# A change to a kernel

A Trainium2 kernel in raw Bass for eight cores. Each change is traced through the code before it is run; then its result is given, and at the end why.

## The inputs

From the reference program:

~~~python
D_MODEL = 1024
BATCH = 8
SEQ = 4096
DEPTH = 4
HEAD_DIM = 64
ATTN_WIDTH = 3 * D_MODEL // 4
ATTN_HEADS = ATTN_WIDTH // HEAD_DIM
DILATED_GROUPS = ((128, 1), (512, 4), (2048, 16))
HEADS_PER_GROUP = ATTN_HEADS // len(DILATED_GROUPS)
ATTN_BLOCK = 128
ROT_DIM = HEAD_DIM // 4
ROPE_THETA = 500000.0
CONV_WIDTH = D_MODEL // 2
CONV_K = 3
SG_WIDTH = D_MODEL // 2
SG_CHUNK = 128
SG_GROUPS = 4
SG_GROUP_CH = SG_WIDTH // SG_GROUPS
N_BRANCH = 3
D_FF = 4 * D_MODEL
PLE_DIM = 256
RMS_EPS = 1e-6
LN_EPS = 1e-5
IN_WIDTH = 3 * ATTN_WIDTH + 3 * CONV_WIDTH + 2 * SG_WIDTH + N_BRANCH * D_MODEL
kernel_name = 'hybrid_gated_dilated_conv_sgu_trunk'
def setup_inputs(seed: int = 0) -> dict:
    key = jax.random.key(seed)
    ks = jax.random.split(key, 24)
    def nrm(k, shape, scale):
        return jax.random.normal(k, shape, dtype=jnp.float32) * scale
    def gain(k, shape):
        return 1.0 + 0.05 * jax.random.normal(k, shape, dtype=jnp.float32)
    x = nrm(ks[0], (BATCH, SEQ, D_MODEL), 1.0)
    p = nrm(ks[1], (DEPTH, BATCH, SEQ, PLE_DIM), 1.0)
    offsets = jax.random.randint(ks[2], (BATCH, 1), 0, 1024, dtype=jnp.int32)
    positions = offsets + jnp.arange(SEQ, dtype=jnp.int32)[None, :]
    return {
        'x': x,
        'p': p,
        'positions': positions,
        'norm_mix_g': gain(ks[3], (DEPTH, D_MODEL)),
        'w_in': nrm(ks[4], (DEPTH, D_MODEL, IN_WIDTH), D_MODEL ** -0.5),
        'conv_w': nrm(ks[5], (DEPTH, CONV_K, CONV_WIDTH), CONV_K ** -0.5),
        'sg_ln_g': gain(ks[6], (DEPTH, SG_WIDTH)),
        'sg_ln_b': nrm(ks[7], (DEPTH, SG_WIDTH), 0.02),
        'sg_w': nrm(ks[8], (DEPTH, SG_GROUPS, SG_CHUNK, SG_CHUNK), SG_CHUNK ** -0.5),
        'sg_b': gain(ks[9], (DEPTH, SG_GROUPS, SG_CHUNK)),
        'w_branch_a': nrm(ks[10], (DEPTH, ATTN_WIDTH, D_MODEL), ATTN_WIDTH ** -0.5),
        'w_branch_b': nrm(ks[11], (DEPTH, CONV_WIDTH, D_MODEL), CONV_WIDTH ** -0.5),
        'w_branch_c': nrm(ks[12], (DEPTH, SG_WIDTH, D_MODEL), SG_WIDTH ** -0.5),
        'w_out': nrm(ks[13], (DEPTH, D_MODEL, D_MODEL), 0.5 * D_MODEL ** -0.5),
        'norm_mlp_g': gain(ks[14], (DEPTH, D_MODEL)),
        'w_up': nrm(ks[15], (DEPTH, D_MODEL, D_FF), D_MODEL ** -0.5),
        'w_down': nrm(ks[16], (DEPTH, D_FF, D_MODEL), 0.5 * D_FF ** -0.5),
        'norm_ple_g': gain(ks[17], (DEPTH, D_MODEL)),
        'w_ple_gate': nrm(ks[18], (DEPTH, D_MODEL, D_MODEL), D_MODEL ** -0.5),
        'w_ple_proj': nrm(ks[19], (DEPTH, PLE_DIM, D_MODEL), 0.5 * PLE_DIM ** -0.5),
        'norm_final_g': gain(ks[20], (D_MODEL,)),
    }
~~~

## The kernel

This version passes the check below. Parts that the changes do not touch are left out, as marked.

~~~python
import math
from contextlib import ExitStack
import numpy as np
import concourse.bass as bass
import concourse.mybir as mybir
from concourse.bass_utils import run_bass_kernel_spmd
F32 = mybir.dt.float32
BF16 = mybir.dt.bfloat16
I32 = mybir.dt.int32
AF = mybir.ActivationFunctionType
ALU = mybir.AluOpType
S = 4096
D = 1024
T = 512
NT = S // T
NB = S // 128
KC = D // 128
NL = 4
INW = 7936
# ... lines 20 to 25 left out
C_X, C_B, C_C = 2304, 2816, 3328
C_SU, C_SV = 3840, 4352
C_G = 4864
# ... lines 29 to 31 left out
class Res:
    __slots__ = ("writers", "readers", "bw", "br", "part", "excl")
    def __init__(self):
        self.writers = {}
        self.readers = {}
        self.bw = {}
        self.br = {}
        self.part = False
        self.excl = False
def merge(dst, src):
    for k, v in src.items():
        if dst.get(k, 0) < v:
            dst[k] = v
class Prog:
    def __init__(self, nc):
        self.nc = nc
        self.streams = {e: [] for e in ENGS}
        self.count = {e: 0 for e in ENGS}
        self.seen = {e: {} for e in ENGS}
        self.semh = {}
        self.res = {}
        self.rr = {"sp": 0, "pool": 0}
        for i in range(NSP):
            self.count["d%d" % i] = 0
        for i in range(NPL):
            self.count["p%d" % i] = 0
    def R(self, *key):
        r = self.res.get(key)
        if r is None:
            r = self.res[key] = Res()
        return r
    def _deps(self, eng, reads, writes, parts, extra=None):
# ... lines 64 to 90 left out
        seen = self.seen[eng]
        st = self.streams[eng]
# ... lines 93 to 107 left out
    def op(self, eng, fn, reads=(), writes=(), parts=()):
# ... lines 109 to 113 left out
    def dma(self, out, in_, reads=(), writes=(), parts=(), q="sp", tr=False):
        n = NSP if q == "sp" else NPL
        i = self.rr[q]
        self.rr[q] = (i + 1) % n
        sem = ("d%d" if q == "sp" else "p%d") % i
        self._deps(q, reads, writes, parts, {sem: self.count[sem]})
        self.count[sem] += 16
        v = self.count[sem]
        if tr:
            self.streams[q].append(("o", lambda e, o=out, i_=in_: e.dma_start_transpose(out=o, in_=i_), sem, 16))
        else:
            self.streams[q].append(("o", lambda e, o=out, i_=in_: e.dma_start(out=o, in_=i_), sem, 16))
        self._mark(sem, v, reads, writes, parts)
    def drain(self):
        for e in ENGS:
            seen = self.seen[e]
# ... lines 130 to 135 left out
    def emit(self):
        nc = self.nc
        with ExitStack() as es:
# ... lines 139 to 150 left out
            def _(e):
                replay(e, "pe")
            @block.scalar
            def _(e):
                replay(e, "act")
            @block.vector
            def _(e):
                replay(e, "dve")
            @block.gpsimd
            def _(e):
                replay(e, "pool")
            @block.sync
            def _(e):
# ... lines 164 to 168 left out
class Mem:
    def __init__(self, nc, lo=16640, hi=229312):
        self.nc = nc
        self.free_ = [(lo, hi)]
        self.ghost = []
        self.n = 0
        self.low = hi - lo
    def tile(self, shape, dtype, name="t", top=False, r=None):
        esz = 2 if dtype == BF16 else 4
        n = esz * int(np.prod(shape[1:]))
        n = (n + 63) // 64 * 64
        order = range(len(self.free_) - 1, -1, -1) if top else range(len(self.free_))
        for i in order:
            a, b = self.free_[i]
            if b - a >= n:
                off = b - n if top else a
                new = (a, b - n) if top else (a + n, b)
                if new[1] > new[0]:
                    self.free_[i] = new
                else:
                    del self.free_[i]
                break
        else:
            assert False, ("SBUF full", name, n, self.free_)
        self.low = min(self.low, sum(b - a for a, b in self.free_))
        t = Tile()
        self.n += 1
        t.h = self.nc.alloc_sbuf_tensor_at("%s_%d" % (name, self.n), list(shape), dtype, offset=off)
        t.off, t.n = off, n
        t.r = r if r is not None else Res()
        keep = []
        for (a, b, res) in self.ghost:
            if a < off + n and off < b:
                for d in (res.writers, res.bw):
                    merge(t.r.writers, d)
                for d in (res.readers, res.br):
                    merge(t.r.readers, d)
                if a < off:
                    keep.append((a, off, res))
                if b > off + n:
                    keep.append((off + n, b, res))
            else:
                keep.append((a, b, res))
        self.ghost = keep
        return t
    def free(self, *ts):
        for t in ts:
            if isinstance(t, (list, tuple)):
                self.free(*t)
                continue
            if isinstance(t, Slots):
                self.free(*t.t)
                continue
            self.ghost.append((t.off, t.off + t.n, t.r))
            fr = sorted(self.free_ + [(t.off, t.off + t.n)])
            out = []
            for a, b in fr:
                if out and out[-1][1] == a:
                    out[-1] = (out[-1][0], b)
                else:
                    out.append((a, b))
            self.free_ = out
class Slots:
    def __init__(self, M, n, shape, dtype, name, top=False):
        self.t = [M.tile(shape, dtype, name, top) for _ in range(n)]
        self.i = -1
        self.n = n
    def next(self):
        self.i = (self.i + 1) % self.n
        return self.t[self.i]
def build_program(nl=NL):
    nc = bass.Bass("TRN2", target_bir_lowering=False)
    P = Prog(nc)
    M = Mem(nc)
# ... lines 243 to 249 left out
    w_in = din("w_in", [NL, D, INW])
    w_a = din("w_a", [NL, 768, D])
    w_b = din("w_b", [NL, 512, D])
    w_c = din("w_c", [NL, 512, D])
    w_out = din("w_out", [NL, D, D])
# ... lines 255 to 260 left out
    convw = din("convw", [128, NL, 4, 3])
    lngb = din("lngb", [128, NL, 2, 4])
    sgb = din("sgb", [NL, 1, 512])
    tril = din("tril", [128, 128])
    maskd = din("mask", [128, 128], I32)
# ... lines 266 to 270 left out
    gD = dscr("gD", [NT, 8, 128, 3, T], BF16)
    yD = dscr("yD", [NT, 128, 14, T], BF16)
    fD = dscr("fD", [NB, 128, 32, 128], BF16)
# ... lines 274 to 278 left out
    class Bank:
        def __init__(self, i):
            self.i = i
            self.r = PSR[i]
        def ap(self, a=0, b=512):
            o = (self.i % 2) * 512
            return PW[self.i // 2][:, o + a:o + b]
    rot = {}
    def bank(lo=0, hi=8):
        i = rot.get((lo, hi), lo)
        rot[(lo, hi)] = lo + (i + 1 - lo) % (hi - lo)
        return Bank(i)
# ... lines 291 to 294 left out
    def mm(outs, reads, writes):
        def fn(e):
            ins = None
            for (o, a, b, s0, s1) in outs:
                ins = e.matmul(o, lhsT=a, rhs=b, start=s0, stop=s1, skip_group_check=True)
            return ins
        P.op("pe", fn, reads=reads, writes=writes)
    def chain(o, pairs):
        n = len(pairs)
        return [(o, a, b, i == 0, i == n - 1) for i, (a, b) in enumerate(pairs)]
    def act(out_, in_, func, reads, writes=(), parts=(), scale=1.0, accum=None):
        if accum is None:
            P.op("act", lambda e: e.activation(out=out_, in_=in_, func=func, scale=scale), reads, writes, parts)
        else:
            P.op("act", lambda e: e.activation(out=out_, in_=in_, func=func, scale=scale, accum_out=accum), reads, writes, parts)
    def tt(eng, out_, a, b, op, reads, writes=(), parts=()):
        P.op(eng, lambda e: e.tensor_tensor(out=out_, in0=a, in1=b, op=op), reads, writes, parts)
    def ts(eng, out_, a, s1, op0, reads, writes=(), parts=(), s2=None, op1=None):
        if op1 is None:
# ... lines 314 to 316 left out
    def stt(out_, a, s, b, op0, op1, reads, writes=(), parts=()):
        P.op("dve", lambda e: e.scalar_tensor_tensor(out=out_, in0=a, scalar=s, in1=b, op0=op0, op1=op1), reads, writes, parts)
    X = M.tile([128, KC, S], BF16, "X")
    XR = [Res() for _ in range(NT)]
    onesb = M.tile([128, 128], BF16, "ones")
    maskb = M.tile([128, 128], I32, "mask")
    trilf = M.tile([128, 128], F32, "tril")
# ... lines 324 to 335 stand in the diff
        P.dma(dst[:, dk:dk + kn, dc:dc + cn], s3[:, k0:k0 + kn, c0:c0 + cn],
              **({"parts": [res]} if part else {"writes": [res]}), q="pool")
    def trig():
        pi = M.tile([128, 96], I32, "pi")
        iv = M.tile([128, 8], F32, "iv")
        pf = M.tile([128, 96], F32, "pf")
        ang = M.tile([128, 96, 8], F32, "ang")
# ... lines 343 to 346 left out
        P.dma(pi[:], pos, writes=[pi.r])
        P.dma(iv[:], invf, writes=[iv.r])
        P.op("dve", lambda e: e.tensor_copy(out=pf[:], in_=pi[:]), [pi.r], [pf.r])
        tt("dve", ang[:], pf[:].unsqueeze(2).broadcast_to([128, 96, 8]), iv[:].unsqueeze(1).broadcast_to([128, 96, 8]),
           ALU.mult, [pf.r, iv.r], [ang.r])
        c1 = 6.28125
        c2 = 2.0 * math.pi - 6.28125
        for which, (sk, sa) in enumerate(((0.0, 0.0), (0.25, 0.5 * math.pi))):
# ... lines 355 to 365 left out
    def gain_tile(i):
        g = M.tile([128, D], F32, "gain")
        P.dma(g[:], gains[i].broadcast_to([128, D]), writes=[g.r])
        return g
    class Norm:
        def __init__(self):
            self.junk = M.tile([128, D], BF16, "junk")
            self.st = Slots(M, 4, [128, 16], F32, "nst")
        def free(self):
            M.free(self.junk, self.st)
        def stats(self, h):
            st = self.st.next()
            act(self.junk[:], h[:], AF.Square, [h.r], [self.junk.r, st.r], scale=1.0 / 32.0, accum=st[:, 0:1])
            ts("pool", st[:, 1:2], st[:, 0:1], RMS_EPS, ALU.add, [st.r], [st.r])
            tt("pool", st[:, 2:3], st[:, 1:2], nhalf[:, 0:1], ALU.pow, [st.r, nhalf.r], [st.r])
            return st
        def apply(self, h, st, g, o):
            stt(o[:], h[:], st[:, 2:3], g[:], ALU.mult, ALU.mult, [h.r, st.r, g.r], [o.r])
    def to_x(blk, b):
        P.dma(X[:, :, b * 128:(b + 1) * 128], blk[:], reads=[blk.r], parts=[XR[b // 4]], tr=True)
# ... lines 386 to 405 stand in the diff
        bias = M.tile([128, 4, 128], F32, "sbias")
        P.dma(sgbs[:].rearrange("p a b -> p (a b)"), sgb[l].broadcast_to([128, 512]), writes=[sgbs.r])
        P.dma(wsf[:], sgwT[l].rearrange("g s t -> s g t"), writes=[wsf.r])
        tt("dve", wsb[:], wsf[:], trilf[:].unsqueeze(1).broadcast_to([128, 4, 128]), ALU.mult, [wsf.r, trilf.r], [wsb.r])
        uts = Slots(M, 2, [128, 4, T], BF16, "uT")
        gvs = Slots(M, 5, [128, 512], F32, "gv")
        vbs = Slots(M, 8, [128, 512], BF16, "vb")
        sts = Slots(M, 2, [128, 4, 16], F32, "sst")
        tts_ = Slots(M, 2, [128, 512], F32, "stt")
        ycs = Slots(M, 2, [128, 4, T], BF16, "yc")
        qks = Slots(M, 3, [128, 2, 512], BF16, "qk")
        vvs = Slots(M, 2, [128, 4, 256], BF16, "vv")
        ras = Slots(M, 2, [128, 8, 16], F32, "ra")
        rbs = Slots(M, 2, [128, 8, 16], F32, "rb")
        cur = {}
        def qkv(g, bi):
            dil = DILS[g]
            nb = NB // dil
            t0 = bi // nb + dil * 128 * (bi % nb)
            sl = slice(t0, t0 + dil * 127 + 1, dil)
            xr = [XR[t] for t in range(t0 // T, (t0 + dil * 127) // T + 1)]
            w = W.g[g]
            ps = bank()
            mm(chain(ps.ap(), [(X[:, kc, sl], w[:, kc, 0:512]) for kc in range(KC)]), [w.r] + xr, [ps.r])
            pv = bank()
            mm(chain(pv.ap(0, 256), [(X[:, kc, sl], w[:, kc, 512:768]) for kc in range(KC)]), [w.r] + xr, [pv.r])
# ... lines 432 to 449 left out
            if bi % 2 == 1:
                P.dma(qkD[g][(bi - 1) * 128:(bi + 1) * 128, :].rearrange("(b p) c -> p b c", p=128), qk[:],
                      reads=[qk.r], parts=[P.R("qkD", g)])
            if bi % 4 == 3:
                for cc in range(2):
                    P.dma(vD[g, cc].rearrange("p (b c) -> p b c", c=128)[:, bi - 3:bi + 1, :], vv[:, :, cc * 128:(cc + 1) * 128],
                          reads=[vv.r], parts=[P.R("vD", g, cc)])
        def spatial(t, ut, vb4):
            yc = ycs.next()
            for g in range(4):
                ps = bank()
                mm([(ps.ap(bb * 128, bb * 128 + 128), vb4[bb][:, g * 128:(g + 1) * 128], wsb[:, g, :], True, True) for bb in range(4)],
                   [wsb.r] + [v.r for v in vb4], [ps.r])
                tq = tts_.next()
                stt(tq[:].rearrange("p (b t) -> p b t", b=4), ps.ap().rearrange("p (b t) -> p b t", b=4), lnsb[:, l, 0, g:g + 1],
                    bias[:, g:g + 1, :].broadcast_to([128, 4, 128]), ALU.mult, ALU.add, [ps.r, bias.r, lnsb.r], [tq.r])
                tt("pool", yc[:, g, :], tq[:], ut[:, g, :], ALU.mult, [tq.r, ut.r], parts=[yc.r])
            P.dma(yD[t][:, 10:14, :], yc[:], reads=[yc.r], parts=[P.R("yD", t)])
        pend = None
        for t in range(NT):
# ... lines 470 to 488 stand in the diff
                b = 4 * t + bb
                ps = bank()
                mm(chain(ps.ap(), [(X[:, kc, b * 128:(b + 1) * 128], W.sv[:, kc, :]) for kc in range(KC)]), [W.sv.r, XR[t]], [ps.r])
                gv = gvs.next()
                act(gv[:], ps.ap(), AF.Gelu, [ps.r], [gv.r])
                P.op("dve", lambda e, st=st, gv=gv, bb=bb: e.bn_stats(out=st[:, bb, 0:6], in_=gv[:]), [gv.r], parts=[st.r])
                gv4.append(gv)
                qkv(0, b)
            for bb in range(4):
                P.op("dve", lambda e, st=st, bb=bb: e.bn_aggr(out=st[:, bb, 6:8], in_=st[:, bb, 0:6]), [st.r], [st.r])
            ts("pool", st[:, :, 8], st[:, :, 7], LN_EPS, ALU.add, [st.r], [st.r])
            tt("pool", st[:, :, 9], st[:, :, 8], nhalf[:], ALU.pow, [st.r, nhalf.r], [st.r])
            for bb in range(4):
# ... lines 502 to 575 stand in the diff
            ps = bank(4, 8)
            if kind == "g":
                w = need(("g", u[1]))
                c0, t = u[2] * 128, u[3]
            elif kind == "b":
                w = need(("b", u[1]))
                c0, t = 0, u[2]
            else:
                w = need(("xc", u[1]))
                c0, t = (0 if kind == "x" else 128), u[2]
            mm(chain(ps.ap(), [(w[:, kc, c0:c0 + 128], X[:, kc, t * T:(t + 1) * T]) for kc in range(KC)]), [w.r, XR[t]], [ps.r])
            if kind == "g":
                ch = u[1] * 2 + u[2]
                go = gos.next()
                act(go[:], ps.ap(), AF.Tanh, [ps.r], [go.r], scale=0.5)
                P.dma(gD[t, ch % 8, :, ch // 8, :], go[:], reads=[go.r], parts=[P.R("gD", t, ch % 8)])
            elif kind == "x":
                st["zx"] = zxs.next()
# ... lines 594 to 633 left out
        def qk_step(i, j, ctx):
# ... lines 635 to 637 left out
            last = (2 * j + 1) % nb == nb - 1
# ... lines 639 to 661 left out
        def pv_step(i, j, ctx):
# ... lines 663 to 690 left out
            sl = slice(j * 256, (j + 1) * 256)
# ... lines 692 to 695 left out
            elif g == 1:
                act(U1[:, sl], pu, AF.Copy, [ps.r], parts=[U1.r])
                t0 = j // 4 + 4 * 256 * (j % 4)
                dsl = Dn[:, t0:t0 + 4 * 255 + 1:4]
                tt("dve", dsl, pd, dsl, ALU.add, [ps.r, Dn.r], [Dn.r])
            else:
                rc = rcs.next()
                ya = yas.next()
                tt("dve", rc[:, 0, :], pd, Dn[:, sl], ALU.add, [ps.r, Dn.r], parts=[rc.r])
                P.op("dve", lambda e: e.reciprocal(out=rc[:, 1, :], in_=rc[:, 0, :]), [rc.r], [rc.r])
                tt("dve", ya[:, 0, :], pu, rc[:, 1, :], ALU.mult, [ps.r, rc.r], parts=[ya.r])
                for gi_, (Ug, d) in ((1, (U1, 4)), (2, (U2, 16))):
                    m = 256 // d
                    tt("dve", ya[:, gi_, :].rearrange("p (m r) -> p m r", r=d),
                       Ug[:].rearrange("p (r m) -> p m r", r=d)[:, j * m:(j + 1) * m, :],
                       rc[:, 1, :].rearrange("p (m r) -> p m r", r=d), ALU.mult, [Ug.r, rc.r], parts=[ya.r])
                P.dma(yD[j // 2].rearrange("p (g c) t -> p g c t", c=2)[:, 0:3, cc, (j % 2) * 256:(j % 2) * 256 + 256], ya[:],
# ... lines 713 to 719 stand in the diff
        si = 0
        for ui, u in enumerate(plan):
            while si < len(steps) and pos_[si] == ui:
                i, j = steps[si]
                if j == 0:
                    ctxs[i] = {}
                    aload(i)
                qk_step(i, j, ctxs[i])
                if j == 2:
                    aload(i + 1)
                if prev is not None:
                    pv_step(prev[0], prev[1], ctxs[prev[0]])
                prev = (i, j)
                si += 1
            unit(u)
            if si == len(steps) and prev is not None and ui > pos_[-1]:
# ... lines 736 to 743 stand in the diff
        for k0 in range(0, K // 128, step):
            w = M.tile([128, step, D], BF16, name, top)
# ... lines 746 to 778 stand in the diff
            if pend:
                h, st, b = pend.pop(0)
                c = csl.next()
                nrm.apply(h, st, g, c)
                to_x(c, b)
        def wout(b, mT):
            h = hq.pop(b)
            for half in range(2):
                ps = bank()
                bb = b % 4
                mm(chain(ps.ap(), [(mT[:, kc, bb * 128:(bb + 1) * 128], wo[kc // 2][:, kc % 2, half * 512:(half + 1) * 512]) for kc in range(KC)]),
                   [mT.r] + [w.r for w in wo], [ps.r])
                stt(h[:, half * 512:(half + 1) * 512], ps.ap(), 0.5, h[:, half * 512:(half + 1) * 512], ALU.mult, ALU.add,
                    [ps.r, h.r], [h.r])
            P.dma(hD[b * 128:(b + 1) * 128, :], h[:], reads=[h.r], writes=[P.R("hD", b)])
            st = nrm.stats(h)
            pend.append((h, st, b))
        mprev = None
        for t in range(NT + 1):
# ... lines 798 to 800 left out
            for oc in range(8):
                if t < NT:
                    i = t * 8 + oc
                    gt = gq.pop(0)
# ... lines 805 to 825 left out
            if t == NT - 1:
                M.free(ysl, gsl, prs, wa, wb_, wc_)
                up = UpW(l)
        while pend:
            fin()
        M.free(wo, msl, hsl, csl, g)
        nrm.free()
        return up
    class UpW:
        def __init__(self, l):
            self.l = l
            self.sl = Slots(M, 4, [128, KC, 256], BF16, "wup")
            self.got = []
            for _ in range(2):
                self.issue()
        def issue(self):
            i = len(self.got)
            if i < 16:
# ... lines 844 to 849 stand in the diff
        wd, wg, wp = [], [], []
        def resident(n):
            for _ in range(n):
                if len(wd) < 16:
                    w = M.tile([128, 2, D], BF16, "wd", True)
                    wload(w, w_down[l], 2 * len(wd), 2, 0, D, w.r, part=False)
                    wd.append(w)
                elif len(wg) < 4:
                    w = M.tile([128, 2, D], BF16, "wg", True)
                    wload(w, w_pg[l], 2 * len(wg), 2, 0, D, w.r, part=False)
                    wg.append(w)
                elif len(wp) < 1:
# ... lines 862 to 867 stand in the diff
        for n, (blk, t) in enumerate(seq):
            if blk > done:
                done = blk
                while len(up.got) <= min(15, blk + 2):
# ... lines 872 to 877 stand in the diff
                ps = bank()
                mm(chain(ps.ap(), [(w[:, kc, ci * 128:(ci + 1) * 128], X[:, kc, t * T:(t + 1) * T]) for kc in range(KC)]), [w.r, XR[t]], [ps.r])
                r_ = rsl.next()
                act(r_[:], ps.ap(), AF.Relu, [ps.r], [r_.r])
                tt("dve", f[:, ci, :], r_[:], r_[:], ALU.mult, [r_.r], parts=[f.r])
            for bb in range(4):
                b = 4 * t + bb
# ... lines 885 to 894 stand in the diff
        psl = Slots(M, 2, [128, 2, 128], BF16, "pb")
        ths = Slots(M, 1, [128, D], F32, "th")
        osl = Slots(M, 1, [128, D], F32 if last else BF16, "o")
# ... lines 898 to 917 stand in the diff
            for kp in range(16):
                if kp % 8 == 0:
                    f = fq.pop(0)
                    fload(2 * b + kp // 8 + 3)
                w = wd[kp]
                o = []
                for k2 in range(2):
                    kc = 2 * kp + k2
                    for half in range(2):
# ... lines 927 to 932 stand in the diff
            tt("dve", h[:], ps[:], h[:], ALU.add, pr + [h.r], [h.r])
            pb = psl.next()
            P.dma(pb[:], pT[l].rearrange("(c p) s -> p c s", p=128)[:, :, b * 128:(b + 1) * 128], writes=[pb.r], q="pool")
            st = nrm.stats(h)
            e = esl.next()
            nrm.apply(h, st, g1, e)
            eT = ets.next()
            P.dma(eT[:], e[:], reads=[e.r], writes=[eT.r], tr=True)
            ctx[b] = (h, eT, pb)
        def p_block(b):
            h, eT, pb = ctx.pop(b)
            ps, pr = pair()
            o = []
            for half in range(2):
                o += chain(ps[:, half * 512:(half + 1) * 512],
                           [(eT[:, kc, :], wg[kc // 2][:, kc % 2, half * 512:(half + 1) * 512]) for kc in range(KC)])
            mm(o, [eT.r] + [w.r for w in wg], pr)
            p2, pr2 = pair()
            o = []
            for half in range(2):
                o += chain(p2[:, half * 512:(half + 1) * 512],
                           [(pb[:, kc, :], wp[0][:, kc, half * 512:(half + 1) * 512]) for kc in range(2)])
            mm(o, [pb.r, wp[0].r], pr2)
            th = ths.next()
            act(th[:], ps[:], AF.Tanh, pr, [th.r], scale=0.5)
            stt(th[:], th[:], 1.0, p2[:], ALU.add, ALU.mult, [th.r] + pr2, [th.r])
            stt(h[:], th[:], 0.5, h[:], ALU.mult, ALU.add, [th.r, h.r], [h.r])
            st = nrm.stats(h)
            o_ = osl.next()
            nrm.apply(h, st, g2, o_)
            if last:
                P.dma(out[b * 128:(b + 1) * 128, :], o_[:], reads=[o_.r], writes=[P.R("out", b)])
            else:
                P.dma(hD[b * 128:(b + 1) * 128, :], h[:], reads=[h.r], writes=[P.R("hD", b)])
                to_x(o_, b)
        for b in range(NB):
# ... lines 969 to 1011 stand in the diff
def _consts():
    s = np.arange(128)[:, None]
    t = np.arange(128)[None, :]
    tril = (s <= t).astype(np.float32)
    cur = s <= t
    prev = s >= t
    m = np.where(np.concatenate([cur, prev], axis=1), 0xFFFF, 0).astype(np.uint16)
    mask = np.ascontiguousarray(m).view(np.int32)
    inv_freq = (np.float32(500000.0) ** (-(np.arange(0, 16, 2, dtype=np.float32) / np.float32(16)))).astype(np.float32)
    return tril, mask, np.ascontiguousarray(np.tile(inv_freq[None, :], (128, 1)))
def _order():
    cols = []
    for dil in DILS:
        nb = NB // dil
        for bi in range(NB):
            cols.append(bi // nb + dil * (128 * (bi % nb) + np.arange(128)))
    return np.stack(cols, axis=1)
_CACHE = {}
def _prep_shared(inp):
    f = lambda a: np.ascontiguousarray(np.asarray(a, dtype=np.float32))
    tril, mask, invf = _consts()
# ... lines 1033 to 1039 left out
    convw = np.ascontiguousarray(cw.reshape(NL, 3, 4, 128).transpose(3, 0, 2, 1))
    sgwT = np.ascontiguousarray(np.asarray(inp["sg_w"], np.float32).transpose(0, 1, 3, 2))
    ln = np.stack([np.asarray(inp["sg_ln_g"], np.float32), np.asarray(inp["sg_ln_b"], np.float32)], axis=1)
    lngb = np.ascontiguousarray(ln.reshape(NL, 2, 4, 128).transpose(3, 0, 1, 2))
# ... lines 1044 to 1057 left out
def run(inp, nl=NL, cores=8, trace=False):
    if nl not in _CACHE:
# ... lines 1060 to 1067 left out
    res = run_bass_kernel_spmd(nc, in_maps, core_ids=list(range(cores)), **({"trace": True} if trace else {}))
    o = np.stack([np.ascontiguousarray(r["out"]) for r in res.results], axis=0)
    return o.astype(np.float32), res
def kernel(**inputs):
    o, _ = run(inputs)
    return o
~~~

## The check

Each version is built for the chip and then run in the instruction-level simulator with its race detector on. The run must end, and the outputs must be finite and agree with the reference within bounds. A version can fail by a data race, a semaphore race, a deadlock, NaN or inf, wrong values, a read of memory that it has not written, or a refusal by the build. The simulator fills memory that was never written with NaN and refuses most reads of bytes that still belong to an earlier tile.

## Change 1, to the kernel above

~~~diff
--- before.py
+++ after.py
@@ -324,12 +324,13 @@
     cwsb = M.tile([128, NL, 4, 3], F32, "cw")
     lnsb = M.tile([128, NL, 2, 4], F32, "ln")
     nhalf = M.tile([128, 4], F32, "nh")
-    P.dma(maskb[:], maskd, writes=[maskb.r])
-    P.dma(trilf[:], tril, writes=[trilf.r])
-    P.dma(cwsb[:], convw, writes=[cwsb.r])
-    P.dma(lnsb[:], lngb, writes=[lnsb.r])
     P.op("dve", lambda e: e.memset(onesb[:], 1.0), writes=[onesb.r])
     P.op("pool", lambda e: e.memset(nhalf[:], -0.5), writes=[nhalf.r])
+    def consts():
+        P.dma(trilf[:], tril, writes=[trilf.r])
+        P.dma(lnsb[:], lngb, writes=[lnsb.r])
+        P.dma(maskb[:], maskd, writes=[maskb.r])
+        P.dma(cwsb[:], convw, writes=[cwsb.r])
     trr = P.R("trD")
     def wload(dst, src, k0, kn, c0, cn, res, dk=0, dc=0, part=True):
         s3 = src.rearrange("(kc p) n -> p kc n", p=128)
@@ -386,20 +387,22 @@
     class A1W:
         def __init__(self, l):
             self.l = l
-            self.su = M.tile([128, KC, 512], BF16, "wsu", top=True)
+            self.su = [M.tile([128, KC, 128], BF16, "wsu", top=True) for _ in range(4)]
             self.sv = M.tile([128, KC, 512], BF16, "wsv", top=True)
             self.g = [None, None, None]
-            wload(self.su, w_in[l], 0, KC, C_SU, 512, self.su.r)
+            for c in range(4):
+                wload(self.su[c], w_in[l], 0, KC, C_SU + 128 * c, 128, self.su[c].r)
             wload(self.sv, w_in[l], 0, KC, C_SV, 512, self.sv.r)
         def group(self, g):
             w = M.tile([128, KC, 768], BF16, "wqkv", top=True)
             for i, c in enumerate((C_Q, C_K, C_V)):
                 wload(w, w_in[self.l], 0, KC, c + 256 * g, 256, w.r, 0, 256 * i)
             self.g[g] = w
-    def phase_a1(l, W):
+    def phase_a1(l, W, first, tail):
         tr = M.tile([128, 96, 24], F32, "tr")
         P.dma(tr[:].rearrange("p a b -> p (a b)"), trD, reads=[trr], writes=[tr.r])
-        W.group(0)
+        if W.g[0] is None:
+            W.group(0)
         wsf = M.tile([128, 4, 128], F32, "wsf")
         wsb = M.tile([128, 4, 128], BF16, "wsb")
         sgbs = M.tile([128, 4, 128], F32, "sgb")
@@ -470,19 +473,15 @@
             ut = uts.next()
             for c in range(4):
                 ps = bank()
-                mm(chain(ps.ap(), [(W.su[:, kc, c * 128:(c + 1) * 128], X[:, kc, t * T:(t + 1) * T]) for kc in range(KC)]),
-                   [W.su.r, XR[t]], [ps.r])
+                mm(chain(ps.ap(), [(W.su[c][:, kc, :], X[:, kc, t * T:(t + 1) * T]) for kc in range(KC)]),
+                   [W.su[c].r, XR[t]], [ps.r])
                 act(ut[:, c, :], ps.ap(), AF.Gelu, [ps.r], parts=[ut.r])
-            if t == 0:
-                ps = bank()
-                mm([(ps.ap(), onesb[:], wsb[:].rearrange("p a b -> p (a b)"), True, True)], [onesb.r, wsb.r], [ps.r])
-                for g in range(4):
-                    stt(bias[:, g, :], ps.ap(g * 128, g * 128 + 128), lnsb[:, l, 1, g:g + 1], sgbs[:, g, :],
-                        ALU.mult, ALU.add, [ps.r, sgbs.r, lnsb.r], parts=[bias.r])
-            if t == 1:
+            if t == 0 and tail is not None:
+                tail()
+            if t == 3:
                 W.group(1)
-            if t == 3:
-                W.group(2)
+            if first is not None and t + 1 < NT:
+                first.tile(t + 1)
             st = sts.next()
             gv4, vb4 = [], []
             for bb in range(4):
@@ -502,74 +501,91 @@
                 vb = vbs.next()
                 ts("dve", vb[:], gv4[bb][:], st[:, bb, 6:7], ALU.subtract, [gv4[bb].r, st.r], [vb.r], s2=st[:, bb, 9:10], op1=ALU.mult)
                 vb4.append(vb)
+            if t == 1:
+                ps = bank()
+                mm([(ps.ap(), onesb[:], wsb[:].rearrange("p a b -> p (a b)"), True, True)], [onesb.r, wsb.r], [ps.r])
+                for g in range(4):
+                    stt(bias[:, g, :], ps.ap(g * 128, g * 128 + 128), lnsb[:, l, 1, g:g + 1], sgbs[:, g, :],
+                        ALU.mult, ALU.add, [ps.r, sgbs.r, lnsb.r], parts=[bias.r])
             if pend is not None:
                 spatial(*pend)
             pend = (t, ut, vb4)
+        if first is not None:
+            first.free()
         for bi in range(4):
             qkv(1, bi)
         spatial(*pend)
         M.free(W.su, W.sv, W.g[0], wsf, wsb, sgbs, bias, uts, gvs, vbs, sts, tts_, ycs)
+        W.group(2)
         for bi in range(4, NB):
             qkv(1, bi)
         M.free(W.g[1])
+        st2 = A2W(l)
         for bi in range(NB):
             qkv(2, bi)
         M.free(W.g[2], tr, qks, vvs, ras, rbs)
-    def phase_a2(l):
-        WI = w_in[l]
-        wsl = Slots(M, 5, [128, KC, 256], BF16, "wst")
+        return st2
+    class A2W:
+        def __init__(self, l):
+            WI = w_in[l]
+            wsl = self.sl = Slots(M, 5, [128, KC, 256], BF16, "wst")
+            def wblock(cols):
+                w = wsl.next()
+                for i, c in enumerate(cols):
+                    wload(w, WI, 0, KC, c, 128, w.r, 0, i * 128)
+                return w
+            def wgate(c):
+                w = wsl.next()
+                wload(w, WI, 0, KC, c, 256, w.r)
+                return w
+            blocks = []
+            plan = []
+            gate = [(g // 2, g % 2, t) for g in range(24) for t in range(NT)]
+            gi = 0
+            def take(n):
+                nonlocal gi
+                r = gate[gi:gi + n]
+                gi += n
+                return [("g",) + u for u in r]
+            for seg in range(6):
+                if seg % 3 == 2:
+                    plan += take(48)
+                else:
+                    c = (seg // 3) * 2 + seg % 3
+                    for t in range(NT):
+                        plan += [("x", c, t), ("c", c, t)] + take(1) + [("b", c, t)] + take(2)
+            seen = set()
+            for u in plan:
+                key = ("g", u[1]) if u[0] == "g" else (("xc", u[1]) if u[0] in "xc" else ("b", u[1]))
+                if key not in seen:
+                    seen.add(key)
+                    blocks.append(key)
+            got = {}
+            nxt = [0]
+            def issue():
+                k = blocks[nxt[0]]
+                nxt[0] += 1
+                if k[0] == "g":
+                    got[k] = wgate(C_G + 256 * k[1])
+                elif k[0] == "xc":
+                    got[k] = wblock((C_X + 128 * k[1], C_C + 128 * k[1]))
+                else:
+                    got[k] = wblock((C_B + 128 * k[1],))
+            def need(k):
+                i = blocks.index(k)
+                while nxt[0] < min(len(blocks), i + 2):
+                    issue()
+                return got[k]
+            self.plan, self.need = plan, need
+            issue()
+            issue()
+    def phase_a2(l, st2):
         zxs = Slots(M, 2, [128, T], F32, "zx")
         ubs = Slots(M, 2, [128, T + 2], F32, "ub")
         acs = Slots(M, 2, [128, T], F32, "ac")
         ybs = Slots(M, 3, [128, T], BF16, "yb")
         gos = Slots(M, 6, [128, T], BF16, "go")
-        def wblock(cols):
-            w = wsl.next()
-            for i, c in enumerate(cols):
-                wload(w, WI, 0, KC, c, 128, w.r, 0, i * 128)
-            return w
-        def wgate(c):
-            w = wsl.next()
-            wload(w, WI, 0, KC, c, 256, w.r)
-            return w
-        blocks = []
-        plan = []
-        gate = [(g // 2, g % 2, t) for g in range(24) for t in range(NT)]
-        gi = 0
-        def take(n):
-            nonlocal gi
-            r = gate[gi:gi + n]
-            gi += n
-            return [("g",) + u for u in r]
-        for seg in range(6):
-            if seg % 3 == 2:
-                plan += take(48)
-            else:
-                c = (seg // 3) * 2 + seg % 3
-                for t in range(NT):
-                    plan += [("x", c, t), ("c", c, t)] + take(1) + [("b", c, t)] + take(2)
-        seen = set()
-        for u in plan:
-            key = ("g", u[1]) if u[0] == "g" else (("xc", u[1]) if u[0] in "xc" else ("b", u[1]))
-            if key not in seen:
-                seen.add(key)
-                blocks.append(key)
-        got = {}
-        nxt = [0]
-        def issue():
-            k = blocks[nxt[0]]
-            nxt[0] += 1
-            if k[0] == "g":
-                got[k] = wgate(C_G + 256 * k[1])
-            elif k[0] == "xc":
-                got[k] = wblock((C_X + 128 * k[1], C_C + 128 * k[1]))
-            else:
-                got[k] = wblock((C_B + 128 * k[1],))
-        def need(k):
-            i = blocks.index(k)
-            while nxt[0] < min(len(blocks), i + 2):
-                issue()
-            return got[k]
+        plan, need = st2.plan, st2.need
         st = {}
         def unit(u):
             kind = u[0]
@@ -713,7 +729,7 @@
                       reads=[ya.r], parts=[P.R("yD", j // 2)])
         aload(0)
         steps = [(i, j) for i in range(6) for j in range(16)]
-        lead, tail = 16, 24
+        lead, tail = 20, 30
         pos_ = [lead + int(round(s * (len(plan) - lead - tail) / len(steps))) for s in range(len(steps))]
         ctxs = {}
         prev = None
@@ -736,8 +752,8 @@
                 pv_step(prev[0], prev[1], ctxs[prev[0]])
                 prev = None
                 M.free(qs, ks, vs, U2, U1, Dn, pts, rcs, yas)
-                mw = merge_weights(l)
-        M.free(wsl, zxs, ubs, acs, ybs, gos)
+                mw = MergeW(l)
+        M.free(st2.sl, zxs, ubs, acs, ybs, gos)
         return mw
     def wpieces(src, K, name, top=False, step=2):
         ts_ = []
@@ -746,33 +762,39 @@
             wload(w, src, k0, step, 0, D, w.r, part=False)
             ts_.append(w)
         return ts_
-    def merge_weights(l):
-        return (wpieces(w_a[l], 768, "wa", True), wpieces(w_b[l], 512, "wb", True),
-                wpieces(w_c[l], 512, "wc", True), wpieces(w_out[l], D, "wo", True))
+    class MergeW:
+        def __init__(self, l):
+            self.ysl = Slots(M, 2, [128, 14, T], BF16, "y", top=True)
+            self.gsl = Slots(M, 4, [128, 3, T], BF16, "g", top=True)
+            self.wa = wpieces(w_a[l], 768, "wa", True)
+            self.wb = wpieces(w_b[l], 512, "wb", True)
+            self.wc = wpieces(w_c[l], 512, "wc", True)
+            self.wo = wpieces(w_out[l], D, "wo", True)
+            self.y0 = self.yload(0)
+            self.g0 = [self.gload(0), self.gload(1)]
+        def yload(self, t):
+            y = self.ysl.next()
+            P.dma(y[:], yD[t], reads=[P.R("yD", t)], writes=[y.r])
+            return y
+        def gload(self, i):
+            gt = self.gsl.next()
+            P.dma(gt[:], gD[i // 8, i % 8], reads=[P.R("gD", i // 8, i % 8)], writes=[gt.r])
+            return gt
     def phase_m(l, hsrc, mw):
-        wa, wb_, wc_, wo = mw
-        ysl = Slots(M, 2, [128, 14, T], BF16, "y")
-        gsl = Slots(M, 4, [128, 3, T], BF16, "g")
+        wa, wb_, wc_, wo = mw.wa, mw.wb, mw.wc, mw.wo
+        ysl, gsl, yload, gload = mw.ysl, mw.gsl, mw.yload, mw.gload
         prs = Slots(M, 6, [128, T], F32, "pr")
         msl = Slots(M, 2, [128, KC, T], BF16, "mT")
         hsl = Slots(M, 3, [128, D], F32, "h")
         csl = Slots(M, 2, [128, D], BF16, "c")
         nrm = Norm()
         g = gain_tile(l * 3 + 1)
-        def yload(t):
-            y = ysl.next()
-            P.dma(y[:], yD[t], reads=[P.R("yD", t)], writes=[y.r])
-            return y
-        def gload(i):
-            gt = gsl.next()
-            P.dma(gt[:], gD[i // 8, i % 8], reads=[P.R("gD", i // 8, i % 8)], writes=[gt.r])
-            return gt
         def hload(b):
             h = hsl.next()
             P.dma(h[:], hsrc[b * 128:(b + 1) * 128, :], reads=[P.R("hD", b)], writes=[h.r])
             return h
-        ys = {0: yload(0)}
-        gq = [gload(0), gload(1)]
+        ys = {0: mw.y0}
+        gq = mw.g0
         hq = {}
         pend = []
         def fin():
@@ -844,6 +866,16 @@
                 w = self.sl.next()
                 wload(w, w_up[self.l], 0, KC, i * 256, 256, w.r, part=False)
                 self.got.append(w)
+    class FLoad:
+        def __init__(self):
+            self.sl = Slots(M, 4, [128, 16, 128], BF16, "fb")
+            self.q = []
+        def load(self, i):
+            if i < 2 * NB:
+                f = self.sl.next()
+                b, hf = i // 2, i % 2
+                P.dma(f[:], fD[b][:, 16 * hf:16 * hf + 16, :], reads=[P.R("fD", b, hf)], writes=[f.r])
+                self.q.append(f)
     def phase_u(l, up):
         fsl = Slots(M, 6, [128, 2, T], BF16, "f")
         rsl = Slots(M, 3, [128, T], F32, "rl")
@@ -862,6 +894,7 @@
                     w = M.tile([128, 2, D], BF16, "wp", True)
                     wload(w, w_pe[l], 0, 2, 0, D, w.r, part=False)
                     wp.append(w)
+        fb = FLoad()
         seq = [(0, t) for t in range(6)] + [(1, t) for t in range(6)] + [(0, 6), (0, 7), (1, 6), (1, 7)]
         seq += [(k, t) for k in range(2, 16) for t in range(NT)]
         done = -1
@@ -872,6 +905,10 @@
                     up.issue()
                 if blk >= 2:
                     resident(2 if blk < 10 else 1)
+            if (blk, t) == (12, 0):
+                fb.load(0)
+            if (blk, t) == (15, 3):
+                fb.load(1)
             w = up.got[blk]
             f = fsl.next()
             for ci in range(2):
@@ -885,10 +922,10 @@
                 P.dma(fD[b][:, 2 * blk:2 * blk + 2, :], f[:, :, bb * 128:(bb + 1) * 128], reads=[f.r], parts=[P.R("fD", b, blk // 8)])
         resident(21)
         M.free(up.sl, fsl, rsl)
-        return wd, wg, wp
+        return wd, wg, wp, fb
     def phase_dp(l, ws, last):
-        wd, wg, wp = ws
-        fsl = Slots(M, 4, [128, 16, 128], BF16, "fb")
+        wd, wg, wp, fb = ws
+        fsl, fq, fload = fb.sl, fb.q, fb.load
         hsl = Slots(M, 4, [128, D], F32, "h")
         esl = Slots(M, 1, [128, D], BF16, "e")
         ets = Slots(M, 2, [128, KC, 128], BF16, "eT")
@@ -898,20 +935,13 @@
         nrm = Norm()
         g1 = gain_tile(l * 3 + 2)
         g2 = gain_tile(NL * 3 if last else (l + 1) * 3)
-        fq = []
-        def fload(i):
-            if i < 2 * NB:
-                f = fsl.next()
-                b, hf = i // 2, i % 2
-                P.dma(f[:], fD[b][:, 16 * hf:16 * hf + 16, :], reads=[P.R("fD", b, hf)], writes=[f.r])
-                fq.append(f)
+        nw = []
         def hload(b):
             h = hsl.next()
             P.dma(h[:], hD[b * 128:(b + 1) * 128, :], reads=[P.R("hD", b)], writes=[h.r])
             return h
         hq = {0: hload(0)}
-        for i in range(3):
-            fload(i)
+        fload(2)
         ctx = {}
         def d_block(b):
             ps, pr = pair()
@@ -927,6 +957,15 @@
                         o.append((ps[:, half * 512:(half + 1) * 512], f[:, kc % 16, :], w[:, k2, half * 512:(half + 1) * 512],
                                   kc == 0, kc == 31))
                 mm(o, [f.r, w.r], pr)
+                if b == NB - 1 and not last:
+                    if kp == 3:
+                        M.free(wd[0:4])
+                        nw.append(A1W(l + 1))
+                    elif kp == 9:
+                        M.free(wd[4:10])
+                        nw[0].group(0)
+                    elif kp == 15:
+                        M.free(wd[10:16])
             h = hq.pop(b)
             if b + 1 < NB:
                 hq[b + 1] = hload(b + 1)
@@ -969,43 +1008,54 @@
             d_block(b)
             if b > 0:
                 p_block(b - 1)
-        M.free(wd, fsl)
-        nw = None if last else A1W(l + 1)
-        p_block(NB - 1)
-        M.free(wg, wp, hsl, esl, ets, psl, ths, osl, g1, g2)
-        nrm.free()
-        return nw
-    def phase_first():
-        g = gain_tile(0)
-        hsl = Slots(M, 4, [128, D], F32, "h")
-        osl = Slots(M, 3, [128, D], BF16, "o")
-        nrm = Norm()
-        pend = None
-        for b in range(NB):
-            h = hsl.next()
+        if last:
+            M.free(wd)
+        M.free(fsl)
+        def tail():
+            p_block(NB - 1)
+            M.free(wg, wp, hsl, esl, ets, psl, ths, osl, g1, g2)
+            nrm.free()
+        if last:
+            tail()
+            return None, None
+        return nw[0], tail
+    class First:
+        def __init__(self):
+            self.g = None
+            self.hsl = Slots(M, 5, [128, D], F32, "h")
+            self.osl = Slots(M, 2, [128, D], BF16, "o")
+            self.nrm = Norm()
+            self.h = {}
+            for b in range(5):
+                self.load(b)
+            self.g = gain_tile(0)
+        def load(self, b):
+            h = self.h[b] = self.hsl.next()
             P.dma(h[:], x_in[b * 128:(b + 1) * 128, :], writes=[h.r])
-            st = nrm.stats(h)
-            if pend is not None:
-                hp, sp_, bp = pend
-                o = osl.next()
-                nrm.apply(hp, sp_, g, o)
-                to_x(o, bp)
-            pend = (h, st, b)
-        hp, sp_, bp = pend
-        o = osl.next()
-        nrm.apply(hp, sp_, g, o)
-        to_x(o, bp)
-        M.free(g, hsl, osl)
-        nrm.free()
+        def tile(self, t):
+            hs = [self.h.pop(b) for b in range(4 * t, 4 * t + 4)]
+            sts = [self.nrm.stats(h) for h in hs]
+            for i, (h, st) in enumerate(zip(hs, sts)):
+                o = self.osl.next()
+                self.nrm.apply(h, st, self.g, o)
+                to_x(o, 4 * t + i)
+                if 4 * t + i + 5 < NB:
+                    self.load(4 * t + i + 5)
+        def free(self):
+            M.free(self.g, self.hsl, self.osl)
+            self.nrm.free()
+    first = First()
+    consts()
     W = A1W(0)
+    first.tile(0)
     trig()
-    phase_first()
+    tail = None
     for l in range(nl):
-        phase_a1(l, W)
-        mw = phase_a2(l)
+        st2 = phase_a1(l, W, first if l == 0 else None, tail)
+        mw = phase_a2(l, st2)
         up = phase_m(l, x_in if l == 0 else hD, mw)
         ws = phase_u(l, up)
-        W = phase_dp(l, ws, l == nl - 1)
+        W, tail = phase_dp(l, ws, l == nl - 1)
     P.drain()
     P.emit()
     return nc, P
~~~

### Trace

1. The diff, in order.
 - The constant loads move into `consts()`, which touches trilf, lnsb, maskb and cwsb.
 - `A1W.su` becomes four [128, 8, 128] tiles. `phase_a1` gains `first` and `tail`, and `group(0)` becomes conditional.
 - In the t loop, the `bias` matmul moves to t == 1, `tail()` runs at t == 0, `W.group(1)` moves to t == 3, and `first.tile(t + 1)` is added.
 - `group(2)` is issued after a free. `A2W` is built before the group-2 qkv loop.
 - `lead, tail` become 20, 30.
 - `MergeW` owns the y and g slots and their first loads.
 - `FLoad` is allocated in `phase_u`, with loads at (12,0) and (15,3).
 - In the last `d_block`, `wd` is freed in parts, and `A1W(l + 1)` and `group(0)` are allocated there.
 - The final `p_block` and its frees are deferred into `tail`.
 - `First` replaces `phase_first`.

2. Constants: does any reader come before its load is recorded? `first = First()` and then `consts()` are recorded before `W = A1W(0)`. trilf is first read in `phase_a1`, and lnsb at t == 1. nhalf is still memset at the top, ahead of the first `stats`. Each reader names the resource of the tile it reads. Closed.

3. `First` slots: there are five h slots, loaded with b = 0..4.
 - `tile(0)` pops 0..3. After each apply it loads 5, 6, 7, 8 into slots 0, 1, 2, 3, each of which was just read.
 - `tile(1)` pops 4..7, all loaded. A middle trip, `tile(4)`, pops 16..19 and loads 21..24.
 - `tile(7)` pops 28..31. The guard `4 * t + i + 5 < NB` stops further loads.
 - Four `stats` calls use four nst slots and are consumed before the next tile.
 - X tile t+1 is written inside trip t, ahead of its reads in trip t+1, under `XR[t+1]`. Closed.

4. `bias` at t == 1: is it used earlier? At t == 0 `pend` is None, so `spatial` does not run. At t == 1 the bias block stands directly before `spatial(*pend)`, and the `stt` calls mark `parts=[bias.r]`. The order holds.

5. Split `su`: chunk c reads columns C_SU + 128c from `W.su[c]`, kc 0..7, the same numbers as the old slice. `M.free` recurses into lists, so `W.su` is freed whole.

6. Partial frees of `wd`: at kp == 3 the matmuls for wd[0..3] of block 31 are already recorded, and each freed tile's Res goes into the ghost list, which `tile` merges. Pieces 4..9 are freed after kp == 9 and 10..15 after kp == 15. No later `d_block` exists. New tiles in that space inherit the waits. Closed on order.

7. Deferred `p_block(31)`: it writes X block 31 under `XR[7]` and hD block 31. Layer l+1 at t = 0 reads `XR[0]` before the call. Tile 7 is read at t = 7, after it. The qkv calls in trip 0 use group 0, blocks 0..3, hence `XR[0]`. Data order is fine. The frees, however, now happen inside the t loop. What is alive while `phase_a1` allocates?

8. Limit in bytes per partition: `hi - lo` = 229312 - 16640 = 212672. Permanent tiles are X 8·4096·2 = 65536, ones 256, mask 512, tril 512, cw 192, ln 128 and nh 16 rounded to 64, together 67200. That leaves 145472.

9. Held by `tail` after a non-last `phase_dp`:
 - wg 4·4096 = 16384; wp 4096; hsl 4·4096 = 16384.
 - esl 2048; ets 4096; psl 2·512 = 1024; ths 4096; osl (BF16) 2048.
 - g1 and g2 8192; Norm junk 2048 plus 4·64 = 256.
 
 The sum is 60672. As a cross-check, with wd 65536 and fb 16384 the phase itself takes 142592, under 145472, which agrees with a passing baseline of the same buffers.

10. Taken by layer 1 before the t loop starts:
 - su 4·2048 plus sv 8192 = 16384, and wqkv for group 0 8·768·2 = 12288, so 28672.
 - tr 96·24·4 = 9216.
 - wsf 2048, wsb 1024, sgb 2048, sbias 2048, so 7168.
 - uT 8192; gv 5·2048 = 10240; vb 8·1024 = 8192; sst 512; stt 4096; yc 8192.
 - qk 3·2048 = 6144; vv 4096; ra 1024; rb 1024.
 
 The sum is 96768. Together with 60672 this is 157440, which is 11968 over 145472.

11. Could something be freed between? `M.free(fsl)` and the three `wd` frees are already excluded from the sum. wg, wp, hsl, esl, ets, psl, ths, osl, g1, g2 and nrm are freed only inside `def tail()`, and after a non-last `phase_dp`, `tail()` is called only at `if t == 0 and tail is not None`. All the Slots constructors stand above that loop. Running down from 145472 - 60672 - 28672 = 56128: after tr 46912, after the spatial constants 39744, uT 31552, gv 21312, vb 13120, sst 12608, stt 8512, yc 320. The first qk tile needs 2048. Even with perfect packing `tile` reaches `assert False, ("SBUF full", ...)`, by qk at the latest. `kernel` calls `run(inputs)` with nl = 4, so layer 1 is built.

12. Does layer 0 escape the same sum? There `tail` is None and `First` holds 5·4096 + 2·2048 + 2304 + 4096 = 30976. With 96768 this is 127744, and `group(1)` at t == 3 makes 140032, under 145472. Layer 0's `phase_a1` fits by total; trig's own frees are in lines left out.

13. Remaining places, briefly. In `MergeW`, `y0` reads `P.R("yD", 0)` after the last `pv_step` has recorded its writes. `fb.load(0)` at (12,0) reads fD half 0, complete after blk 7. `fb.load(1)` at (15,3) reads block 0's half 1, whose last part is written by trip (15,0). `fload(2)` then follows in `phase_dp`. These are in order.

14. Weighing: the data orders traced hold. The overlap of the deferred block's buffers with the whole `phase_a1` working set exceeds SBUF by 11968 bytes on a deterministic allocator, so it needs no schedule. The forecast is that the build stops with the "SBUF full" assertion while laying out layer 1, before any simulation.

Verdict before the run: the build refuses it (chance of passing: 4 in 100).

### Result

The version was refused by the build.

~~~text
AssertionError: ('SBUF full', 'qk', 2048, [(130688, 130944), (143232, 143296)])
  line 1054, in build_program: st2 = phase_a1(l, W, first if l == 0 else None, tail)
  line 419, in phase_a1: qks = Slots(M, 3, [128, 2, 512], BF16, "qk")
  line 233, in __init__: self.t = [M.tile(shape, dtype, name, top) for _ in range(n)]
  line 192, in tile: assert False, ("SBUF full", name, n, self.free_)
~~~

## Trying a fix

Steps 8 to 11 found this fault. The message's 2048 is the first `qk` tile, and its gaps, 256 and 64 bytes, are step 11's 320. A repair must keep the deferred block but lay out the buffers from `gvs` to `rbs` after `tail()` frees its own.

~~~diff
--- before.py
+++ after.py
@@ -412,13 +412,4 @@
         tt("dve", wsb[:], wsf[:], trilf[:].unsqueeze(1).broadcast_to([128, 4, 128]), ALU.mult, [wsf.r, trilf.r], [wsb.r])
         uts = Slots(M, 2, [128, 4, T], BF16, "uT")
-        gvs = Slots(M, 5, [128, 512], F32, "gv")
-        vbs = Slots(M, 8, [128, 512], BF16, "vb")
-        sts = Slots(M, 2, [128, 4, 16], F32, "sst")
-        tts_ = Slots(M, 2, [128, 512], F32, "stt")
-        ycs = Slots(M, 2, [128, 4, T], BF16, "yc")
-        qks = Slots(M, 3, [128, 2, 512], BF16, "qk")
-        vvs = Slots(M, 2, [128, 4, 256], BF16, "vv")
-        ras = Slots(M, 2, [128, 8, 16], F32, "ra")
-        rbs = Slots(M, 2, [128, 8, 16], F32, "rb")
         cur = {}
         def qkv(g, bi):
@@ -477,6 +468,16 @@
                    [W.su[c].r, XR[t]], [ps.r])
                 act(ut[:, c, :], ps.ap(), AF.Gelu, [ps.r], parts=[ut.r])
-            if t == 0 and tail is not None:
-                tail()
+            if t == 0:
+                if tail is not None:
+                    tail()
+                gvs = Slots(M, 5, [128, 512], F32, "gv")
+                vbs = Slots(M, 8, [128, 512], BF16, "vb")
+                sts = Slots(M, 2, [128, 4, 16], F32, "sst")
+                tts_ = Slots(M, 2, [128, 512], F32, "stt")
+                ycs = Slots(M, 2, [128, 4, T], BF16, "yc")
+                qks = Slots(M, 3, [128, 2, 512], BF16, "qk")
+                vvs = Slots(M, 2, [128, 4, 256], BF16, "vv")
+                ras = Slots(M, 2, [128, 8, 16], F32, "ra")
+                rbs = Slots(M, 2, [128, 8, 16], F32, "rb")
             if t == 3:
                 W.group(1)
~~~

Before `tail()` layer 1 now adds 24576 bytes to the 60672 and 28672 held, within 145472. Nothing before that call uses the moved slots, and layer 0 allocates in its old order. After the frees, `group(1)` finds 12288 contiguous bytes, and `A2W` gets the lowest 20480, as in layer 0, so later phases should lay out alike. The remaining risk is a data or race fault that the refusal hid. Chance of passing: 88 in 100.

The patched version passed the check.

The pass confirms that all layers build and that no hidden data or race fault shows in the simulator; the patched version was not run on a chip. The patch cures the fault for the check. It gives up some freedom of overlap: slots from `gvs` on may reuse bytes of the deferred block, and then wait for its last uses. The run prints no layout, so the forecast's placement of `A2W` stays unshown. A repair did not have to move every slot from `gvs` on: the four from `qks` to `rbs` take 6144 + 4096 + 1024 + 1024 = 12288 bytes, more than the excess of 11968, and the failed build had placed everything ahead of them. That smaller move was not run.

## Why change 1 failed

The rule is the code's own allocator limit: every tile that is live while `phase_a1` is laid out must fit beside the buffers still held for `tail()`, because `Mem.tile` hands out only free bytes. Before the change `p_block(NB - 1)` and its frees ran inside `phase_dp`, ahead of every allocation of `phase_a1`.

On a chip. The build refuses this version, so no program exists and nothing reaches a chip.

The trace in hindsight. The forecast was right. Steps 9 to 11 decided it, and the message confirms their remainder exactly. The cross-check of step 9 also holds: 60672 + 65536 + 16384 = 142592, within 145472. Step 12 left trig's frees to unprinted lines; the build passed layer 0 and stopped in layer 1, where `tail` is held. The order checks of steps 3 to 7 and 13 were open after the refusal; the pass of the patched version, which leaves those orders as they were, bears them out for the check.

To carry over. When a change defers a block together with its frees into a later phase, add the bytes it still holds to those of every other tile live at each allocation before the deferred call, in a layer where the deferral is active. The sum must stay within the limit, and each new tile must also find one free range that is long enough.
